# A change to a kernel

A Trainium2 kernel in raw Bass. Each change is traced through the code before it is run; then its result is given, and at the end why.

## The inputs

From the reference program:

~~~python
D_MODEL = 1024
BATCH = 1
SEQ = 256
DEPTH = 4
N_MIXERS = 3
HEAD_DIM = 64
PLE_DIM = 256
D_FF = 4 * D_MODEL
NORM_EPS = 1e-6
NEG_INF = -1e30
Q_BLOCK = 128
REL_BUCKETS = 32
REL_MAX_DIST = 128
REL_HEADS = D_MODEL // HEAD_DIM
DA_HEADS = D_MODEL // (2 * HEAD_DIM)
DA_IN = 3 * D_MODEL
NSA_HEADS = D_MODEL // HEAD_DIM
NSA_KV_GROUPS = 4
NSA_GROUP_SIZE = NSA_HEADS // NSA_KV_GROUPS
NSA_CMP_LEN = 32
NSA_CMP_STRIDE = 16
NSA_CMP_HIDDEN = 256
NSA_SEL_LEN = 64
NSA_TOP_N = 16
NSA_WINDOW = 512
NSA_Q_CHUNK = 64
NSA_FORCE_SCORE = 1e4
NSA_KV_DIM = NSA_KV_GROUPS * HEAD_DIM
NSA_IN = NSA_HEADS * HEAD_DIM + 6 * NSA_KV_DIM + 3 * NSA_HEADS
FOX_HEADS = D_MODEL // HEAD_DIM
FOX_IN = 3 * D_MODEL + FOX_HEADS
N_DA = (DEPTH + 2) // 3
N_NSA = (DEPTH + 1) // 3
N_FOX = DEPTH // 3
DEPTH_2 = 2
D_FF_2 = 2816
SSD_EXPAND = 2
SSD_D_INNER = SSD_EXPAND * D_MODEL
SSD_HEAD_DIM = 64
SSD_HEADS = SSD_D_INNER // SSD_HEAD_DIM
SSD_GROUPS = 4
SSD_HPG = SSD_HEADS // SSD_GROUPS
def setup_inputs(seed=0):
    out = dict(first_inputs(seed))
    for name, value in second_inputs(seed + 1).items():
        if name != "x":
            out[name + "_2"] = value
    return out
def setup_inputs(seed=0):
    import zlib
    import numpy as np
    out = dict(_drawn_inputs(seed))
    spreads = {}
    factors = {'da_subln': 2.905,
     'ln_ffn1_2': 8.0,
     'ln_mix_2': 7.162,
     'conv_b_2': 30.361,
     'd_skip_2': 28.112,
     'ssd_norm_2': 39.371,
     'q_lora_norm_2': 8.0,
     'kv_lora_norm_2': 8.0,
     'q_norm_2': 8.0,
     'k_norm_2': 8.0,
     'ln_ffn2_2': 8.0}
    for name, (base, spread) in spreads.items():
        noise = np.random.default_rng([zlib.crc32(name.encode()), seed]).standard_normal(out[name].shape)
        drawn = base * np.exp(spread * noise) if base else spread * noise
        out[name] = __import__('jax').numpy.asarray(drawn.astype(out[name].dtype))
    for name, factor in factors.items():
        out[name] = (out[name] * factor).astype(out[name].dtype)
    return out
~~~

## The kernel

This version passes the check below. Parts that the changes do not touch are left out, as marked.

~~~python
import math
from contextlib import ExitStack, contextmanager
import numpy as np
import concourse.bass as bass
from concourse import mybir
from concourse.alu_op_type import AluOpType as ALU
F32 = mybir.dt.float32
F32R = mybir.dt.float32r
I32 = mybir.dt.int32
ACT = mybir.ActivationFunctionType
AX = mybir.AxisListType
P = 128
D = 1024
S = 256
NT = S // P
DC = D // P
DEPTH = 4
# ... lines 18 to 21 left out
H64 = 16
NB = 32
# ... lines 24 to 32 left out
        self.eng, self.n, self.per, self.i, self.last = eng, {}, {}, None, None
        self.m = 0
    def adds(self, s, k=1):
        self.n[s] = self.n.get(s, 0) + k
        self.last = s
        return k
    def skip(self, s, k=1):
        self.n[s] = self.n.get(s, 0) + k
    def sofar(self, s, back=0):
        v = self.n.get(s, 0) - back
        if self.i is not None and self.per.get(s, 0):
            return self.i * self.per[s] + v
        return v
    def next(self, s, k=1):
        self.skip(s, k)
        return self.sofar(s)
# ... lines 49 to 111 left out
def build(nc, d, out, stop=None):
    ctx = ExitStack()
    with ctx:
        sb = lambda n, s, dt=F32: ctx.enter_context(nc.sbuf_tensor(n, s, dt))
        sem = lambda n: ctx.enter_context(nc.semaphore(n))
# ... lines 117 to 119 left out
        xT = sb("xT", [P, DC, S])
        yT = sb("yT", [P, DC, S])
        ahl = sb("ahl", [P, DC, 2, S], F32R)
        ah, al = ahl[:, :, 0, :], ahl[:, :, 1, :]
        ar = sb("ar", [P, 14336])
        ar_r = sb("ar_r", [P, 4096], F32R)
        ident = sb("ident", [P, P])
# ... lines 127 to 129 left out
        gT = sb("gT", [P, P])
        g2 = sb("g2", [P, P])
        st = sb("st", [P, S])
        sm = sb("sm", [P, 652])
        ps = ctx.enter_context(nc.psum_tensor("ps", [P, 8, 512], F32))
# ... lines 135 to 139 left out
        s_mm = sem("s_mm")
        s_md = sem("s_md")
        s_wd = sem("s_wd")
        s_in = sem("s_in")
# ... lines 144 to 147 left out
        s_ev = sem("s_ev")
        s_evd = sem("s_evd")
        s_a = sem("s_a")
        s_d = sem("s_d")
# ... lines 152 to 154 left out
        s_sq = sem("s_sq")
        s_ss = sem("s_ss")
        s_std = sem("s_std")
        s_rt = sem("s_rt")
        s_rb = sem("s_rb")
        s_rs = sem("s_rs")
        s_st = sem("s_st")
        s_un = sem("s_un")
        s_oh = sem("s_oh")
        s_ol = sem("s_ol")
# ... lines 165 to 173 left out
        s_x = sem("s_x")
        s_tp = sem("s_tp")
# ... lines 176 to 178 left out
        s_scd = sem("s_scd")
# ... lines 180 to 197 left out
        s_mixa = sem("s_mixa")
# ... lines 199 to 215 left out
        s_qd = sem("s_qd")
# ... lines 217 to 229 left out
        s_tri = sem("s_tri")
# ... lines 231 to 236 stand in the diff
            v = t[:, at:at + n]
            if len(shape) == 2:
                return v
            names = "abcd"[:len(shape) - 1]
            return v.rearrange(f"p ({' '.join(names)}) -> p {' '.join(names)}", **{c: s for c, s in zip(names[1:], shape[2:])})
        qk = view(ar, 0, [P, DC, 2, S])
        vv = view(ar, 4096, [P, NT, D])
        bias = view(ar, 6144, [P, H64, S])
# ... lines 245 to 257 left out
        std, r2 = view(sm, 608, [P, 2]), view(sm, 610, [P, 2])
        bank = lambda b: ps[:, b, :].rearrange("p (g t) -> p g t", g=2)
# ... lines 260 to 278 left out
        def sp_wide(E, w, cols, kc=DC):
# ... lines 280 to 296 left out
        def sp_glu(E, w13, w2, between=None):
# ... lines 298 to 308 left out
        def act_hi(E):
            n = E.m
            if n >= len(sizes):
                return
            E.m += 1
            if n >= NS:
                E.eng.wait_ge(*read[n - NS])
            slot = n % NS
            E.eng.wait_ge(s_raw[slot], landed[n])
            nc.scalar.activation(wh[:, slot, 0:sizes[n]], raw[:, slot, 0:sizes[n]], ACT.Copy).then_inc(s_hi, E.adds(s_hi))
        def dve_lo(E):
            n = E.m
            if n >= len(sizes):
                return
            E.m += 1
            slot = n % NS
            E.eng.wait_ge(s_hi, n + 1)
            nc.vector.tensor_tensor(wl[:, slot, 0:sizes[n]], raw[:, slot, 0:sizes[n]], wh[:, slot, 0:sizes[n]].bitcast(F32), ALU.subtract).then_inc(s_lo, E.adds(s_lo))
        def pe_block(E, cols, kc):
            n = E.m
            E.m += 1
            E.eng.wait_ge(s_lo, n + 1)
            return n, wv(wh, n % NS, cols, kc), wv(wl, n % NS, cols, kc)
        def ends(E, n, last, s):
            last.then_inc(s, E.adds(s))
            read[n] = (s, E.n[s])
        def mm3(o, wa, wb, xa, xb, start, stop):
            nc.tensor.matmul(o, wa, xa, start=start, stop=False)
            nc.tensor.matmul(o, wa, xb, start=False, stop=False)
            return nc.tensor.matmul(o, wb, xa, start=False, stop=stop)
        def pe_T(E, xa, xb, b0, s, cols=S, kc=DC, k0=0, first=True, final=True, width=S, between=None):
# ... lines 340 to 352 left out
        def pe_freeing(E, b0, s):
            n, a, b = pe_block(E, S, DC)
            for k in range(DC):
                for m in range(2):
                    c = slice(m * P, (m + 1) * P)
                    last = mm3(bank(b0)[:, m, :], a[:, k, c], b[:, k, c], ah[:, k], al[:, k], k == 0 and m == 0, k == DC - 1 and m == 1)
                if k < DC - 1:
                    last.then_inc(s_fr, E.adds(s_fr))
            ends(E, n, last, s)
# ... lines 362 to 368 left out
        def pe_wide(E, b0, s, between=None):
# ... lines 370 to 384 left out
        def pe_pair(E, b0, s, after=None, xa=ah, xb=al, first=True, final=True):
# ... lines 386 to 398 left out
        def pe_rows(E, xa, xb, out, s, cols=512, kcs=(4, 4)):
# ... lines 400 to 416 left out
        def pe_sums(E, pair, pairs, b, at=0):
            E.eng.wait_ge(s_sq, E.next(s_sq))
            for c in (2 * pair, 2 * pair + 1):
                for q in range(NT):
                    last = nc.tensor.matmul(ps[:, b, S + q:S + q + 1], sq[:, at + c, q * P:(q + 1) * P], ones[:, 0:1],
                                            start=c == 0 and q == 0, stop=c == 2 * pairs - 1 and q == 1)
            if pair == pairs - 1:
                last.then_inc(s_ss, E.adds(s_ss))
        def pe_spread(E, b, s):
            E.eng.wait_ge(s_rt, E.next(s_rt))
            for q in range(NT):
                last = nc.tensor.matmul(ps[:, b, q * P:(q + 1) * P], r2[:, q:q + 1].to_broadcast([P, P]), ident[:, :], start=True, stop=True)
            last.then_inc(s, E.adds(s))
# ... lines 430 to 451 left out
        def act_square(E, pair, src, s=s_sq):
            nc.scalar.activation(sq[:, 2 * pair:2 * pair + 2, :], src, ACT.Square).then_inc(s, E.adds(s))
        def act_std(E, nch, b):
            E.eng.wait_ge(s_ss, E.next(s_ss))
            nc.scalar.activation(std, ps[:, b, S:S + 2], ACT.Sqrt, scale=1.0 / (nch * P), bias=epsc).then_inc(s_std, E.adds(s_std))
        epsc = sm[:, 612:613]
        def dve_spread(E, b):
            E.eng.wait_ge(s_rs, E.next(s_rs))
            nc.vector.tensor_copy(st[:, :], ps[:, b, 0:S]).then_inc(s_st, E.adds(s_st))
            E.eng.wait_ge(s_st, E.sofar(s_st))
        def dve_rstd(E):
            E.eng.wait_ge(s_std, E.next(s_std))
            nc.vector.reciprocal(r2, std).then_inc(s_rt, E.adds(s_rt))
        def act_normed(E, nch, b, oh, mid=0, hi=0):
            act_std(E, nch, b)
            for _ in range(mid):
                act_hi(E)
            for c in range(nch):
                E.eng.wait_ge(s_un, E.next(s_un))
                nc.scalar.activation(oh[:, c, :], tn[:, c, :], ACT.Copy).then_inc(s_oh, E.adds(s_oh))
            for _ in range(hi):
                act_hi(E)
        def dve_normed(E, src, gcol, nch, b, oh, ol, mid=0, lo=0):
# ... lines 475 to 489 left out
        def act_scaled(E, gcol, squares=True, his=(), chunks=range(DC), freed=False):
# ... lines 491 to 503 left out
        def dve_scaled(E, gcol, c):
            E.eng.wait_ge(s_oh, E.next(s_oh))
            if gcol is None:
                nc.vector.tensor_tensor(al[:, c, :], xT[:, c, :], ah[:, c, :].bitcast(F32), ALU.subtract).then_inc(s_ol, E.adds(s_ol))
            else:
                nc.vector.scalar_tensor_tensor(out=al[:, c, :], in0=xT[:, c, :], scalar=gcol(c), in1=ah[:, c, :].bitcast(F32),
                                               op0=ALU.mult, op1=ALU.subtract).then_inc(s_ol, E.adds(s_ol))
# ... lines 511 to 514 left out
            def square(q, h):
                E.eng.wait_ge(s_mm, E.next(s_mm))
                nc.scalar.activation(sq[:, 4 * q + 2 * h:4 * q + 2 * h + 2, :], bank(4 + 2 * q + h), ACT.Square, accum_out=ssq[:, q, h:h + 1]).then_inc(s_yq, E.adds(s_yq))
# ... lines 518 to 561 left out
        def pe_rows_turned(E, held=0):
# ... lines 563 to 587 left out
        def pe_down(E, u, n, s, after=None):
# ... lines 589 to 685 left out
        def act_p_rows(E):
            E.eng.wait_ge(s_pt0, E.next(s_pt0))
            nc.scalar.activation(pT[:, :, :], bank(0), ACT.Copy).then_inc(s_pth, E.adds(s_pth))
# ... lines 689 to 695 stand in the diff
                c = slice(m * P, (m + 1) * P)
# ... lines 697 to 703 left out
# ... lines 704 to 747 stand in the diff
                E.eng.wait_ge(s_md, E.next(s_md))
                E.eng.wait_ge(s_sg, E.next(s_sg))
                nc.vector.scalar_tensor_tensor(out=w, in0=w, scalar=1.0, in1=bank(j), op0=ALU.add, op1=ALU.mult).then_inc(s_d, E.adds(s_d))
                E.eng.wait_ge(s_d, E.sofar(s_d))
                x = xT[:, 2 * j:2 * j + 2, :]
                nc.vector.scalar_tensor_tensor(out=x, in0=w, scalar=0.5, in1=x, op0=ALU.mult, op1=ALU.add).then_inc(s_x, E.adds(s_x, 2))
# ... lines 754 to 774 stand in the diff
# ... lines 775 to 798 left out
        def pe_glu(E, s_up, final=False):
# ... lines 800 to 841 left out
        def act_glu(E, final=False):
# ... lines 843 to 901 left out
        def dve_added(E, scale, gcol=None, los=(0, 0, 0, 1), s=s_x, ready=s_md, b0=4):
# ... lines 903 to 914 left out
        v4 = vv.rearrange("p q (j n) -> p q j n", n=P)
# ... lines 916 to 919 left out
        gates = view(sm, 16, [P, NT, 48])
        g6 = gates.rearrange("p q (j c b) -> p q j c b", c=2, b=3)
        COLS = ((0, P), (P, 384))
        def pe_attention(E, n, score, value, wide, last=None):
            scd, e, pc, od = (E.n.get(s, 0) for s in (s_scd, s_e, s_pc, s_od))
# ... lines 925 to 962 left out
        AHEAD = ((("k", 1),), (("v", 1), ("q", 2)), (("k", 2),), (("v", 2), ("q", 3)), (("k", 3),), (("v", 3),), (), ())
        FIRST = (("q", 0), ("k", 0), ("v", 0), ("q", 1))
        LATER = tuple(s for turn in AHEAD for s in turn)
        def pe_strip(E, kind, b, m, blk):
# ... lines 967 to 969 left out
            for k in range(DC):
                if kind == "v":
                    last = mm3(o, ah[:, k, c], al[:, k, c], wa[:, k, :], wb[:, k, :], m == 0 and k == 0, m == 1 and k == DC - 1)
                else:
                    last = mm3(o, wa[:, k, c], wb[:, k, c], ah[:, k], al[:, k], m == 0 and k == 0, m == 1 and k == DC - 1)
            if m:
# ... lines 976 to 984 stand in the diff
            for c in range(2):
# ... lines 986 to 992 stand in the diff
# ... lines 993 to 1011 left out
            def begun(s):
                E.eng.wait_ge(s_ev, evicted[s] - 1)
                blk = pe_block(E, S, DC)
                pe_strip(E, s[0], 7, 0, blk)
                return blk
# ... lines 1017 to 1023 stand in the diff
                turn(j)
                if j + 1 == n and last is not None:
# ... lines 1026 to 1029 left out
                if len(AHEAD[j]) > 1:
                    blk = begun(AHEAD[j][1])
                    pe_strip(E, AHEAD[j][1][0], 7, 1, blk)
            for s in (s_e, s_pc, s_od):
# ... lines 1034 to 1039 stand in the diff
                for c in range(2):
                    for q, (a, b) in enumerate(COLS):
# ... lines 1042 to 1047 left out
            def square(j):
                E.eng.wait_ge(s_od, E.next(s_od))
                if E.seen(s_hn, 1):
                    E.eng.wait_ge(s_hn, E.sofar(s_hn, 1))
                for q in range(NT):
                    act = nc.scalar.activation(osq[:, j % 2, q, :], o4[:, q, j, :], ACT.Square, accum_out=hs[:, 8 * q + j:8 * q + j + 1])
                act.then_inc(s_hn, E.adds(s_hn))
# ... lines 1055 to 1072 left out
        def dve_attention(E, n, kind, scale, table, wide=64, strips=False):
# ... lines 1074 to 1089 left out
            def out(j):
# ... lines 1091 to 1103 left out
                if wide == P:
                    dst = orow.rearrange("p q (j c n) -> p c q j n", c=2, n=P)[:, :, :, j % 4, :]
# ... lines 1106 to 1147 left out
        def pe_turn(E, src, ready, step=0):
# ... lines 1149 to 1154 left out
        def pe_turn_half(n):
            def early(E):
                def last(od):
                    E.eng.wait_ge(s_od, od + n - 4)
                    for b in range(2):
                        pe_turn_bank(E, b, orow)
                return last
# ... lines 1162 to 1166 left out
        def act_turn(E, scale=1.0, oh=None):
# ... lines 1168 to 1174 left out
        def dve_turn(E, scale=1.0, oh=None, ol=None):
# ... lines 1176 to 1183 left out
        xrow = orow
        grow = view(ar, 2048, [P, P])
        g2row = view(ar, 2176, [P, P])
        lrow = view(ar, 11008, [P, 512])
        lprod = view(ar, 11520, [P, 2, 2, 64])
        rel = view(sm, 144, [P, H64])
        crev = view(ar, 3088, [P, 512])
        brow = view(ar, 13312, [P, 512])
# ... lines 1192 to 1200 left out
        n2 = at
# ... lines 1202 to 1205 left out
        bfc = view(sm, 126, [P, 1])
# ... lines 1207 to 1214 stand in the diff
                e.dma_start(g2row[at:at + n, :], flat(d[name]).rearrange("(r n) -> r n", n=P)).then_inc(s_gn, 16)
            e.dma_start(rel[0:NB, :], d["rel_bias"]).then_inc(s_gn, 16)
            e.dma_start(crev[0:NB + 1, :], d["c_rev"]).then_inc(s_gn, 16)
# ... lines 1218 to 1242 left out
        def act_flip(E, half):
            for b in range(4):
                at = 8 * half + 2 * b
                E.eng.wait_ge(s_tp, E.next(s_tp))
                last = nc.scalar.activation(bias[:, at:at + 2, :], bank(2 + b), ACT.Copy)
            last.then_inc(s_mixa, E.adds(s_mixa))
        def pe_start(E):
            E.eng.wait_ge(s_in, n_in)
# ... lines 1251 to 1288 stand in the diff
            nc.vector.tensor_tensor(lprod[:, :, :, :], lv[:, :, :, 0, :], lv[:, :, :, 1, :], ALU.mult).then_inc(s_d, E.adds(s_d))
            E.eng.wait_ge(E.last, E.sofar(E.last))
            nc.vector.tensor_reduce(lsum[:, :, :], lprod[:, :, :, :], AX.X, ALU.add).then_inc(s_mix, E.adds(s_mix))
        def dve_lam_end(E):
            E.eng.wait_ge(s_mixa, E.next(s_mixa, 2))
            for n, layer in enumerate(DA_L):
                nc.vector.tensor_scalar(lamn[:, n:n + 1], lsum[:, n, 1:2], lsum[:, n, 0:1], -LAM_INIT[layer], ALU.subtract, ALU.add).then_inc(s_d, E.adds(s_d))
                nc.vector.tensor_scalar(subl[:, n:n + 1], g2[:, n:n + 1], 1.0 - LAM_INIT[layer], None, ALU.mult).then_inc(s_d, E.adds(s_d))
        g1 = lambda layer, which: (lambda c: gT[:, (layer * 4 + which) * DC + c:(layer * 4 + which) * DC + c + 1])
        gg = lambda name, layer, n: (lambda c: g2[:, G2[name] + layer * n + c:G2[name] + layer * n + c + 1])
        def sp_qkv(E, w, between=None, narrow=None):
# ... lines 1300 to 1307 left out
        def pe_first(E, b):
            blk = pe_block(E, S, DC)
            for m in range(2):
# ... lines 1311 to 1340 stand in the diff
            act_strip(E, "q", 1, 7)
# ... lines 1342 to 1344 left out
        def act_subln(E):
            E.eng.wait_ge(s_hn, E.sofar(s_hn))
            nc.scalar.activation(hs[:, :], hs[:, :], ACT.Sqrt, scale=1.0 / P, bias=epsc).then_inc(s_mixa, E.adds(s_mixa))
# ... lines 1348 to 1363 left out
        fx = view(ar, 10240, [P, S])
# ... lines 1365 to 1373 left out
        def pe_narrow(E, cols, kc, xa, xb, b, s):
# ... lines 1375 to 1377 left out
            for k in range(kc):
                c = slice(k * cols, k * cols + P)
# ... lines 1380 to 1411 stand in the diff
            act_attention(E, 8, False, True)
            act_turn(E)
        def dve_fox(E):
            nc.vector.tensor_tensor(fpk, ident[:, 0:16:2], ident[:, 32:48:2], ALU.add).then_inc(s_d, E.adds(s_d))
            for at in (65, 97):
                E.eng.wait_ge(s_d, E.sofar(s_d))
                nc.vector.tensor_tensor(fpk, fpk, ident[:, at:at + 16:2], ALU.add).then_inc(s_d, E.adds(s_d))
# ... lines 1419 to 1427 stand in the diff
            nc.vector.tensor_tensor(fm[h, :], fm[h, :], fn[h, :], ALU.subtract).then_inc(s_d, E.adds(s_d))
# ... lines 1429 to 1442 left out
        qn = lambda c: qk[:, c, 0, :]
        vsel = view(ar, 4096, [P, NT, DC, 64])
# ... lines 1445 to 1450 stand in the diff
        gur = view(ar, 11264, [P, 2, S])
        kcT = view(sm, 160, [P, 60])
# ... lines 1453 to 1457 left out
        def sp_nsa(E):
# ... lines 1459 to 1468 left out
            for h in range(2):
                v = wv(raw, E.m % NS, 512, 4)
                src = w[512 * h:512 * h + 512, :].rearrange("(k p) n -> p k n", p=P)
# ... lines 1472 to 1480 stand in the diff
                E.eng.wait_ge(s_op, E.next(s_op))
                E.eng.wait_ge(s_ev, ev + n + 1)
                for h in range(2):
                    blk, a, b = pe_block(E, S, DC)
# ... lines 1485 to 1490 stand in the diff
                for m in range(2):
                    last = nc.tensor.transpose(ps[:, n, 64 * m:64 * m + 60], gur[0:60, n, m * P:(m + 1) * P], ident[0:60, 0:60])
            last.then_inc(s_tp, E.adds(s_tp))
            E.eng.wait_ge(s_ev, ev + 7)
# ... lines 1495 to 1505 left out
            for g in range(4):
                for k in range(2):
# ... lines 1508 to 1513 stand in the diff
                    last = nc.tensor.matmul(ps[:, 5 + h % 2, a:a + NCMP], qn(h // 2)[lo, q * P:(q + 1) * P], kcT[lo, h // 4::4], start=True, stop=True)
            last.then_inc(s_mixp, E.adds(s_mixp))
            E.eng.wait_ge(s_ev, ev + 11)
# ... lines 1517 to 1520 left out
            for q in range(NT):
# ... lines 1522 to 1529 left out
                E.eng.wait_ge(s_mixa, E.next(s_mixa))
                for g in range(4):
                    last = nc.tensor.matmul(ps[:, 6 + g // 2, (g % 2) * S:(g % 2) * S + S], pcT[:, g, :], vbd[:, g, :, :].rearrange("p h n -> p (h n)"), start=True, stop=True)
# ... lines 1533 to 1542 stand in the diff
                for g in range(4):
                    src = ps[64 * (g % 2):64 * (g % 2) + 64, v, S * (g // 2):S * (g // 2) + S]
                    nc.scalar.activation(dst[0:64, g, :], src, ACT.Copy)
                    last = nc.scalar.activation(dst[64:P, g, 0:S - 1], src[:, 1:S], ACT.Copy)
# ... lines 1547 to 1553 stand in the diff
                nc.scalar.activation(gah[n], gat, ACT.Copy).then_inc(s_uh, E.adds(s_uh))
# ... lines 1555 to 1583 left out
            nc.scalar.activation(pc[:, :, 0:NCMP], pc[:, :, 0:NCMP], ACT.Exp).then_inc(s_mixa, E.adds(s_mixa))
            E.skip(s_mix)
            act_hi(E)
            for q in range(NT):
                E.eng.wait_ge(s_mm, E.next(s_mm))
# ... lines 1589 to 1595 stand in the diff
                E.eng.wait_ge(s_mixp, E.next(s_mixp))
                nc.scalar.activation(pcT[:, :, :], ps[:, 5, :].rearrange("p (g n) -> p g n", g=4), ACT.Copy).then_inc(s_mixa, E.adds(s_mixa))
                E.skip(s_mixp)
                E.skip(s_mix)
# ... lines 1600 to 1611 stand in the diff
                    last = nc.vector.tensor_scalar(gat[:, a, :].rearrange("p (n g) -> p n g", g=4), src, g2[:, col:col + 1], None, ALU.add)
# ... lines 1613 to 1615 left out
                nc.vector.tensor_tensor(gal[v], gat, gah[v].bitcast(F32), ALU.subtract).then_inc(s_op, E.adds(s_op))
# ... lines 1617 to 1663 left out
            nc.vector.tensor_tensor(p15, p15, csm[:, :].unsqueeze(2).to_broadcast([P, 32, NCMP]), ALU.mult).then_inc(s_mix, E.adds(s_mix))
            dve_lo(E)
            dve_lo(E)
            for q in range(NT):
                E.skip(s_mixa)
# ... lines 1669 to 1674 stand in the diff
# ... lines 1675 to 1996 left out
            def square(g, q):
                E.eng.wait_ge(s_gt, eight + 2 * g + q + 1)
                nc.scalar.activation(zt[:, q, :], xs[:, q, g, :], ACT.Square, accum_out=ssum[:, q, g:g + 1]).then_inc(s_s2, 1)
# ... lines 2000 to 2311 left out
            def gate(j):
                if j:
                    E.eng.wait_ge(s_sg, sg + j)
                pe_T(E, ah, al, 7, s_mm)
# ... lines 2316 to 2392 left out
            def gate(b):
                E.eng.wait_ge(s_mm, E.next(s_mm))
                nc.scalar.activation(ge2[b][:, :, :], bank(7), ACT.Tanh, scale=0.5).then_inc(s_sg, E.adds(s_sg))
                act_hi(E)
# ... lines 2397 to 2629 left out
        def _(eng):
# ... lines 2631 to 2645 left out
# ... lines 2646 to 2653 stand in the diff
        def _(eng):
            E = Track(eng)
            pe_start(E)
            for layer in range(DEPTH):
# ... lines 2658 to 2661 left out
                else:
# ... lines 2663 to 2669 stand in the diff
                raise ValueError(f"{E.m} blocks used, {len(sizes)} loaded")
# ... lines 2671 to 2682 stand in the diff
# ... lines 2683 to 2687 left out
# ... lines 2688 to 2694 stand in the diff
                raise ValueError(f"{E.m} blocks rounded, {len(sizes)} loaded")
# ... lines 2696 to 2716 stand in the diff
# ... lines 2717 to 2719 left out
# ... lines 2720 to 2726 stand in the diff
# ... lines 2727 to 2746 left out
~~~

## The check

Each version is built for the chip and then run in the instruction-level simulator with its race detector on. The run must end, and the outputs must be finite and agree with the reference within bounds. A version can fail by a data race, a semaphore race, a deadlock, NaN or inf, wrong values, a read of memory that it has not written, or a refusal by the build. The simulator fills memory that was never written with NaN and refuses most reads of bytes that still belong to an earlier tile.

## Change 1, to the kernel above

~~~diff
--- before.py
+++ after.py
@@ -231,6 +231,9 @@
         s_xr = sem("s_xr")
         s_xt = sem("s_xt")
         s_fr = sem("s_fr")
+        s_qk = sem("s_qk")
+        s_ng = sem("s_ng")
+        s_x0 = sem("s_x0")
         scratch = nc.dram_tensor("bias_rows", [H64, 512], F32, kind="Internal").ap()
         def view(t, at, shape):
             n = math.prod(shape[1:])
@@ -689,7 +692,7 @@
         def dve_p_rows(E):
             E.eng.wait_ge(s_pth, E.next(s_pth))
             nc.vector.tensor_tensor(pTl[:, :, :], bank(0), pT[:, :, :].bitcast(F32), ALU.subtract).then_inc(s_ptl, E.adds(s_ptl))
-        def pe_ple(E, normed):
+        def pe_ple(E):
             E.eng.wait_ge(s_ptl, E.next(s_ptl))
             n, a, b = pe_block(E, D, 2)
             for m in range(DC):
@@ -704,44 +707,24 @@
             pe_pair(E, 4, s_mm, lambda k: pe_rows_later(E, k))
             E.skip(s_sg, 4)
             pe_T(E, ah, al, 6, s_mm)
-            if normed:
-                pe_sums(E, 0, 4, 0)
-            if normed:
-                pe_T(E, ah, al, 7, s_mm)
-                for b in range(1, 4):
-                    pe_sums(E, b, 4, 0)
-                pe_spread(E, 3, s_rb)
-            else:
-                pe_freeing(E, 7, s_mm)
-        def act_ple(E, normed, gcol=None):
+            pe_freeing(E, 7, s_mm)
+        def act_ple(E, gcol):
             act_hi(E)
             def gate(j):
                 E.eng.wait_ge(s_mm, E.next(s_mm))
                 nc.scalar.activation(sg[:, 2 * j:2 * j + 2, :], bank(4 + j), ACT.Tanh, scale=0.5).then_inc(s_sg, E.adds(s_sg))
-            def square(j):
-                if normed:
-                    E.eng.wait_ge(s_x, E.next(s_x, 2))
-                    act_square(E, j, xT[:, 2 * j:2 * j + 2, :])
             gate(0)
             gate(1)
             act_hi(E)
-            square(0)
-            square(1)
             act_hi(E)
             gate(2)
-            if normed:
-                act_hi(E)
-                square(2)
-                gate(3)
-                square(3)
-            else:
-                act_hi(E)
-                act_scaled(E, gcol, chunks=range(0, 4), freed=True)
-                gate(3)
-                act_scaled(E, gcol, chunks=range(4, DC - 1), freed=True)
-                act_scaled(E, gcol, chunks=range(DC - 1, DC))
-                act_hi(E)
-        def dve_ple(E, gcol=None):
+            act_hi(E)
+            act_scaled(E, gcol, chunks=range(0, 4), freed=True)
+            gate(3)
+            act_scaled(E, gcol, chunks=range(4, DC - 1), freed=True)
+            act_scaled(E, gcol, chunks=range(DC - 1, DC))
+            act_hi(E)
+        def dve_ple(E, gcol):
             dve_lo(E)
             def add(j):
                 w = sg[:, 2 * j:2 * j + 2, :]
@@ -754,21 +737,15 @@
             add(0)
             add(1)
             dve_lo(E)
-            if gcol is None:
-                dve_lo(E)
-                add(2)
-                dve_lo(E)
-                add(3)
-            else:
-                add(2)
-                dve_lo(E)
-                for c in range(4):
-                    dve_scaled(E, gcol, c)
-                add(3)
-                for c in range(4, DC):
-                    dve_scaled(E, gcol, c)
-                dve_lo(E)
-                dve_lo(E)
+            add(2)
+            dve_lo(E)
+            for c in range(4):
+                dve_scaled(E, gcol, c)
+            add(3)
+            for c in range(4, DC):
+                dve_scaled(E, gcol, c)
+            dve_lo(E)
+            dve_lo(E)
         tg = view(ar, 12288, [P, 2, 2, S])
         gr = view(ar, 13312, [P, 2, 2, S])
         fin = view(ar, 4096, [P, NT, D])
@@ -976,9 +953,41 @@
                 ends(E, n, last, s_mm)
         def act_strip(E, kind, i, b):
             E.eng.wait_ge(s_mm, E.next(s_mm))
-            dst = vv[:, :, S * i:S * i + S] if kind == "v" else qk[:, 2 * i:2 * i + 2, "qk".index(kind), :]
-            nc.scalar.activation(dst, bank(b), ACT.Copy).then_inc(s_ev, E.adds(s_ev))
+            if kind == "v":
+                for q in range(NT):
+                    last = nc.scalar.activation(vv[:, q, S * i:S * i + S], bank(b)[:, q, :], ACT.Copy, scale=r2[:, q:q + 1])
+                last.then_inc(s_ev, E.adds(s_ev))
+            else:
+                nc.scalar.activation(qk[:, 2 * i:2 * i + 2, "qk".index(kind), :], bank(b), ACT.Copy).then_inc(s_ev, E.adds(s_ev))
             act_hi(E)
+        def pool_times_root(E, x):
+            nc.gpsimd.tensor_tensor(x, x, st[:, :].unsqueeze(1).to_broadcast([P, x.shape[1], S]), ALU.mult).then_inc(s_qk, E.adds(s_qk))
+        def pool_strips(E, narrow=False):
+            E.eng.wait_ge(s_st, E.next(s_st))
+            for n, (kind, i) in enumerate(FIRST + LATER):
+                if n == 2 and narrow:
+                    E.skip(s_ev)
+                E.skip(s_ev)
+                if kind != "v":
+                    E.eng.wait_ge(s_ev, E.sofar(s_ev))
+                    pool_times_root(E, qk[:, 2 * i:2 * i + 2, "qk".index(kind), :])
+        def pool_nsa(E):
+            E.eng.wait_ge(s_st, E.next(s_st))
+            for v in range(2):
+                E.eng.wait_ge(s_ev, E.next(s_ev))
+                dst = kk[v].rearrange("p g a b -> p g (a b)")
+                lo, up = dst[0:64], dst[64:P, :, 0:S - 1]
+                nc.gpsimd.tensor_tensor(lo, lo, st[0:64, :].unsqueeze(1).to_broadcast([64, 4, S]), ALU.mult)
+                nc.gpsimd.tensor_tensor(up, up, st[64:P, 1:S].unsqueeze(1).to_broadcast([64, 4, S - 1]), ALU.mult).then_inc(s_qk, E.adds(s_qk))
+            E.skip(s_ev)
+            for j in range(4):
+                E.eng.wait_ge(s_ev, E.next(s_ev))
+                pool_times_root(E, qk[:, 2 * j:2 * j + 2, 0, :])
+            E.skip(s_ev, 2)
+            for v in range(2):
+                E.eng.wait_ge(s_ev, E.next(s_ev))
+                pool_times_root(E, qk.rearrange("p (g v) a t -> p g v a t", v=2)[:, :, v, 1, :])
+            E.skip(s_ev, 2)
         def pe_scores(E, score, j, scd):
             if j >= 2:
                 E.eng.wait_ge(s_scd, scd + j - 1)
@@ -986,7 +995,7 @@
                 for q, (a, b) in enumerate(COLS):
                     mm = score(j, c, slice(q * P, (q + 1) * P), slice(0, b - a), ps[:, 2 * (j % 2) + c, a:b])
             mm.then_inc(s_sc, E.adds(s_sc))
-        def pe_attention_strips(E, score, value, wide, ev, scd, last=None):
+        def pe_attention_strips(E, score, value, wide, ev, scd, qk0, last=None):
             n, e, pc, od = 8, *(E.n.get(s, 0) for s in (s_e, s_pc, s_od))
             evicted = {s: ev + k + 1 for k, s in enumerate(FIRST + LATER)}
             def turn(j):
@@ -1017,7 +1026,7 @@
             for j in range(n):
                 if j + 1 < n:
                     if j % 2:
-                        E.eng.wait_ge(s_ev, evicted["k", (j + 1) // 2])
+                        E.eng.wait_ge(s_qk, qk0 + 2 * ((j + 1) // 2) + 2)
                     pe_scores(E, score, j + 1, scd)
                 if AHEAD[j]:
                     blk = begun(AHEAD[j][0])
@@ -1034,6 +1043,7 @@
                 E.skip(s, n)
             E.skip(s_scd, n)
             E.skip(s_ev, len(LATER))
+            E.skip(s_qk, n)
         def act_attention(E, n, squares=False, strips=False):
             def exps(j):
                 E.eng.wait_ge(s_mx, E.next(s_mx))
@@ -1207,8 +1217,9 @@
         cmaskv = view(sm, 220, [P, NT, 16])
         cw2k, cw2v = view(sm, 256, [P, 2, 64]), view(sm, 384, [P, 2, 64])
         def sp_first(E):
+            E.eng.dma_start(xrow[:, :, :], d["x"][0].rearrange("(q p) n -> p q n", p=P)).then_inc(s_in, 16)
+        def act_first(E):
             e = E.eng
-            e.dma_start(xrow[:, :, :], d["x"][0].rearrange("(q p) n -> p q n", p=P)).then_inc(s_in, 16)
             e.dma_start(ident[:, :], d["c_ident"]).then_inc(s_in, 16)
             e.dma_start(grow[:, :], flat(d["norm_g"]).rearrange("(r n) -> r n", n=P)).then_inc(s_gn, 16)
             for name, at, n in packs:
@@ -1251,38 +1262,58 @@
             for b in range(4):
                 for c in (2 * b, 2 * b + 1):
                     for q in range(NT):
-                        o = ps[:, b, (c % 2) * S + q * P:(c % 2) * S + (q + 1) * P]
+                        o = ps[:, 4 + b, (c % 2) * S + q * P:(c % 2) * S + (q + 1) * P]
                         last = nc.tensor.transpose(o, xrow[:, q, c * P:(c + 1) * P], ident[:, :])
                 last.then_inc(s_tp, E.adds(s_tp))
             E.eng.wait_ge(s_gn, n_gn)
             E.eng.wait_ge(s_g, E.next(s_g))
-            nc.tensor.transpose(ps[:, 4, 0:P], grow[:, :], ident[:, :])
-            nc.tensor.transpose(ps[:, 4, P:P + n2], g2row[0:n2, :], ident[0:n2, 0:n2]).then_inc(s_tp, E.adds(s_tp))
-            nc.tensor.matmul(ps[0:H64, 5, :], rel[0:NB + 1, :], crev[0:NB + 1, :], start=True, stop=True).then_inc(s_tp, E.adds(s_tp))
-            for b in range(4):
-                pe_sums(E, b, 4, 6)
-            pe_spread(E, 7, s_rb)
-            E.skip(s_ev, 4)
+            nc.tensor.transpose(ps[:, 2, 0:P], grow[:, :], ident[:, :])
+            nc.tensor.transpose(ps[:, 2, P:P + n2], g2row[0:n2, :], ident[0:n2, 0:n2]).then_inc(s_tp, E.adds(s_tp))
+            nc.tensor.matmul(ps[0:H64, 3, :], rel[0:NB + 1, :], crev[0:NB + 1, :], start=True, stop=True).then_inc(s_tp, E.adds(s_tp))
             E.skip(s_mix)
             E.skip(s_mixa, 2)
-        def act_start(E):
+        def pe_chunks(E, b0, s):
+            n, a, b = pe_block(E, S, DC)
+            for m in range(2):
+                c = slice(m * P, (m + 1) * P)
+                for k in range(DC):
+                    if m == 0:
+                        E.eng.wait_ge(s_ol, E.next(s_ol))
+                    last = mm3(bank(b0)[:, m, :], a[:, k, c], b[:, k, c], ah[:, k], al[:, k], m == 0 and k == 0, m == 1 and k == DC - 1)
+            ends(E, n, last, s)
+        def act_start(E, gcol):
+            E.skip(s_tp, 4)
+            E.eng.wait_ge(s_tp, E.next(s_tp))
+            nc.scalar.activation(gT[:, :], ps[:, 2, 0:P], ACT.Copy)
+            nc.scalar.activation(g2[:, 0:n2], ps[:, 2, P:P + n2], ACT.Copy).then_inc(s_a, E.adds(s_a))
+            act_hi(E)
+            E.eng.wait_ge(s_tp, E.next(s_tp))
+            nc.scalar.activation(brow[0:H64, :], ps[0:H64, 3, :], ACT.Copy).then_inc(s_mixa, E.adds(s_mixa))
+            E.eng.wait_ge(s_a, E.sofar(s_a))
+            for c in range(DC):
+                E.eng.wait_ge(s_x0, c // 2 + 1)
+                nc.scalar.activation(ah[:, c, :], xT[:, c, :], ACT.Copy, scale=gcol(c)).then_inc(s_oh, E.adds(s_oh))
+            act_hi(E)
             for b in range(4):
-                E.eng.wait_ge(s_tp, E.next(s_tp))
-                act_square(E, b, bank(b))
-                nc.scalar.activation(xT[:, 2 * b:2 * b + 2, :], bank(b), ACT.Copy).then_inc(s_ev, E.adds(s_ev))
-            E.eng.wait_ge(s_tp, E.next(s_tp))
-            nc.scalar.activation(gT[:, :], ps[:, 4, 0:P], ACT.Copy)
-            nc.scalar.activation(g2[:, 0:n2], ps[:, 4, P:P + n2], ACT.Copy).then_inc(s_a, E.adds(s_a))
-            E.eng.wait_ge(s_tp, E.next(s_tp))
-            nc.scalar.activation(brow[0:H64, :], ps[0:H64, 5, :], ACT.Copy).then_inc(s_mixa, E.adds(s_mixa))
+                act_square(E, b, xT[:, 2 * b:2 * b + 2, :], s_qd if b < 3 else s_sq)
+            act_hi(E)
+            act_hi(E)
         def act_lam(E):
             E.eng.wait_ge(s_mix, E.next(s_mix))
             nc.scalar.activation(lsum[:, :, :], lsum[:, :, :], ACT.Exp).then_inc(s_mixa, E.adds(s_mixa))
-        def dve_start(E):
+        def dve_start(E, gcol):
             nc.vector.memset(ones[:, :], 1.0)
             nc.vector.memset(epsc, EPS)
             nc.vector.memset(rel[NB:NB + 1, :], 1.0).then_inc(s_g, E.adds(s_g))
+            for b in range(4):
+                E.eng.wait_ge(s_tp, b + 1)
+                nc.vector.tensor_copy(xT[:, 2 * b:2 * b + 2, :], bank(4 + b)).then_inc(s_x0, E.adds(s_x0))
+            dve_lo(E)
             E.eng.wait_ge(s_a, 1)
+            for c in range(DC):
+                dve_scaled(E, gcol, c)
+            for _ in range(3):
+                dve_lo(E)
         def dve_lam(E):
             E.eng.wait_ge(s_const, n_const)
             lv = lrow.rearrange("p (l a b n) -> p l a b n", l=2, a=2, b=2)
@@ -1311,30 +1342,45 @@
                 pe_strip(E, "vq"[b - 6], b, m, blk)
         hs = view(sm, 128, [P, 16])
         osq = view(ar, 13056, [P, 2, NT, P])
+        def pe_value_strip(E, b):
+            pe_added_sums(E, 3, 3)
+            blk = pe_block(E, S, DC)
+            pe_strip(E, "v", b, 0, blk)
+            pe_spread(E, 3, s_rs)
+            pe_strip(E, "v", b, 1, blk)
         def pe_da(E, layer):
-            ev, scd = E.n.get(s_ev, 0), E.n.get(s_scd, 0)
+            ev, scd, qk0 = E.n.get(s_ev, 0), E.n.get(s_scd, 0), E.n.get(s_qk, 0)
             score = pe_scores_heads(lambda j: qk[:, j, 1, :])
-            pe_pair(E, 0, s_mm)
-            pe_first(E, 6)
+            if layer == 0:
+                pe_chunks(E, 0, s_mm)
+                pe_T(E, ah, al, 1, s_mm)
+            else:
+                pe_pair(E, 0, s_mm)
+            pe_value_strip(E, 6)
+            E.eng.wait_ge(s_st, E.next(s_st))
             if layer == 0:
                 pe_flip(E, 0)
                 pe_first(E, 7)
                 pe_flip(E, 1)
-                E.eng.wait_ge(s_ev, ev + 2)
+                E.eng.wait_ge(s_qk, qk0 + 2)
                 pe_scores(E, score, 0, scd)
                 E.eng.wait_ge(s_mixa, E.next(s_mixa))
             else:
-                E.eng.wait_ge(s_ev, ev + 2)
+                blk = pe_block(E, S, DC)
+                pe_strip(E, "q", 7, 0, blk)
+                E.eng.wait_ge(s_qk, qk0 + 2)
                 pe_scores(E, score, 0, scd)
-                pe_first(E, 7)
+                pe_strip(E, "q", 7, 1, blk)
             E.skip(s_ev, 4)
-            pe_attention_strips(E, score, lambda j, c, t: v4[:, t, j, :], P, ev, scd)
+            pe_attention_strips(E, score, lambda j, c, t: v4[:, t, j, :], P, ev, scd, qk0)
             E.skip(s_mixa)
             pe_held(32, 7)
             pe_turn(E, orow, s_mix, 1)
         def act_da(E, layer):
+            act_std(E, DC, 3)
             act_strip(E, "q", 0, 0)
             act_strip(E, "k", 0, 1)
+            E.eng.wait_ge(s_rs, E.next(s_rs))
             act_strip(E, "v", 0, 6)
             if layer == 0:
                 act_flip(E, 0)
@@ -1380,32 +1426,37 @@
                 last = mm3(ps[:, b, 0:S], wh[:, n % NS, c], wl[:, n % NS, c], xa[:, k], xb[:, k], k == 0, k == kc - 1)
             ends(E, n, last, s)
         def pe_fox(E):
-            ev, scd = E.n.get(s_ev, 0) + 1, E.n.get(s_scd, 0)
+            ev, scd, qk0 = E.n.get(s_ev, 0) + 1, E.n.get(s_scd, 0), E.n.get(s_qk, 0)
             score = pe_scores_heads(lambda j: qk[:, j, 1, :], True)
             pe_pair(E, 0, s_mm)
+            pe_added_sums(E, 3, 3)
             pe_narrow(E, 16, 8, ah, al, 2, s_mm)
+            pe_spread(E, 3, s_rs)
             pe_first(E, 6)
+            E.eng.wait_ge(s_st, E.next(s_st))
             pe_first(E, 7)
             E.skip(s_ev, 5)
             E.skip(s_mix)
             E.skip(s_mixa)
-            E.eng.wait_ge(s_ev, ev + 2)
+            E.eng.wait_ge(s_qk, qk0 + 2)
             E.eng.wait_ge(s_go, E.next(s_go))
             early, late = pe_turn_half(8)
             pe_scores(E, score, 0, scd)
-            pe_attention_strips(E, score, lambda j, c, t: v4[:, t, j, 64 * c:64 * c + 64], 64, ev, scd, early(E))
+            pe_attention_strips(E, score, lambda j, c, t: v4[:, t, j, 64 * c:64 * c + 64], 64, ev, scd, qk0, early(E))
             late(E)
         def act_forget(E):
             E.eng.wait_ge(s_mm, E.next(s_mm))
-            nc.scalar.activation(fx[0:H64, :], ps[0:H64, 2, 0:S], ACT.Identity, bias=bfc[0:H64, :]).then_inc(s_ev, E.adds(s_ev))
+            nc.scalar.activation(fx[0:H64, :], ps[0:H64, 2, 0:S], ACT.Copy).then_inc(s_ev, E.adds(s_ev))
             act_hi(E)
             E.eng.wait_ge(s_mix, E.next(s_mix))
             nc.scalar.activation(fn[0:H64, :], fn[0:H64, :], ACT.Exp).then_inc(s_a, E.adds(s_a))
             E.eng.wait_ge(E.last, E.sofar(E.last))
             nc.scalar.activation(fn[0:H64, :], fn[0:H64, :], ACT.Ln, bias=1.0).then_inc(s_mixa, E.adds(s_mixa))
         def act_fox(E):
+            act_std(E, DC, 3)
             act_strip(E, "q", 0, 0)
             act_strip(E, "k", 0, 1)
+            E.eng.wait_ge(s_rs, E.next(s_rs))
             act_forget(E)
             act_strip(E, "v", 0, 6)
             act_strip(E, "q", 1, 7)
@@ -1419,9 +1470,16 @@
             nc.vector.tensor_scalar(fcl[:, :], mask[:, :], 0.0, None, ALU.mult)
             E.eng.wait_ge(s_d, E.sofar(s_d))
             nc.vector.tensor_copy(fsel[:, :, :], fpk.unsqueeze(2).to_broadcast([P, 8, P])).then_inc(s_d, E.adds(s_d))
-            for _ in range(3):
+            dve_rstd(E)
+            dve_lo(E)
+            dve_spread(E, 3)
+            for _ in range(2):
                 dve_lo(E)
             h = slice(0, H64)
+            nc.vector.tensor_tensor(fx[h, :], fx[h, :], st[h, :], ALU.mult).then_inc(s_d, E.adds(s_d))
+            E.eng.wait_ge(s_d, E.sofar(s_d))
+            nc.vector.tensor_scalar(fx[h, :], fx[h, :], bfc[h, :], None, ALU.add).then_inc(s_d, E.adds(s_d))
+            E.eng.wait_ge(s_d, E.sofar(s_d))
             nc.vector.tensor_scalar(fm[h, :], fx[h, :], 0.0, None, ALU.min).then_inc(s_d, E.adds(s_d))
             nc.vector.scalar_tensor_tensor(out=fn[h, :], in0=fx[h, :], scalar=-1.0, in1=fx[h, :], op0=ALU.mult, op1=ALU.min).then_inc(s_mix, E.adds(s_mix))
             E.eng.wait_ge(s_mixa, E.next(s_mixa))
@@ -1445,6 +1503,7 @@
         vwin = view(ar, 5120, [P, NT, DC, 64])
         kk = [view(ar, 10240, [P, 4, 16, 16]), view(ar, 11264, [P, 4, 16, 16])]
         yf = yT[:, :, :].rearrange("p c t -> p (c t)")
+        nr2 = view(sm, 128, [P, 2])
         gat = yf[:, 0:960].rearrange("p (a n) -> p a n", a=16)
         gu, gz, ge = (yf[:, 960 + 240 * k:1200 + 240 * k].rearrange("p (v m n) -> p v m n", v=2, m=2) for k in range(3))
         fwd = ar_fwd = view(ar, 12544, [P, 480])
@@ -1472,9 +1531,11 @@
                 load(E, [(v[:, :, 256 * n:256 * n + 256], src[:, :, 1792 + 512 * n:2048 + 512 * n]) for n in range(2)], BLK)
             sp_downs(E, d["nsa_w_out"][0])
         def pe_nsa(E):
-            ev = E.n.get(s_ev, 0)
+            ev, qk0 = E.n.get(s_ev, 0), E.n.get(s_qk, 0)
             pe_pair(E, 0, s_mm)
+            pe_added_sums(E, 3, 3)
             pe_rows(E, ah, al, lambda q: ps[:, 2, 64 * q:64 * q + 48], s_mm, cols=48, kcs=(8,))
+            pe_spread(E, 3, s_rs)
             for j in range(4):
                 pe_T(E, ah, al, 4 + j, s_mm)
             for n in range(2):
@@ -1485,6 +1546,7 @@
                     for k in range(DC):
                         last = mm3(ps[0:60, n, 0:S], gah[n][:, 8 * h + k], gal[n][:, 8 * h + k], a[:, k, :], b[:, k, :], h == 0 and k == 0, h == 1 and k == DC - 1)
                     ends(E, blk, last, s_mm if h else s_wd)
+            E.eng.wait_ge(s_st, E.next(s_st))
             pe_T(E, ah, al, 3, s_mm)
             E.eng.wait_ge(s_ev, ev + 9)
             for n in range(2):
@@ -1508,6 +1570,7 @@
                     last = nc.tensor.matmul(ps[0:NCMP, 1, 64 * g:64 * g + 64], ge[:, 1, k, g::4], cw2v[:, k, :], start=k == 0, stop=k == 1)
             last.then_inc(s_mixp, E.adds(s_mixp))
             E.eng.wait_ge(s_mixa, E.next(s_mixa, 3))
+            E.eng.wait_ge(s_qk, qk0 + 6)
             for q in range(NT):
                 for h in range(H64):
                     lo, a = slice(64 * (h % 2), 64 * (h % 2) + 64), (q * 8 + h // 2) * 16
@@ -1533,10 +1596,13 @@
                 last.then_inc(s_mixp, E.adds(s_mixp))
             E.skip(s_mix)
             early, late = pe_turn_half(16)
+            E.eng.wait_ge(s_qk, qk0 + 8)
+            E.skip(s_qk, 8)
             pe_attention(E, 16, pe_scores_heads(lambda j: qk[:, 2 * (j % 8 // 2) + j // 8, 1, :]),
                          lambda j, c, t: (vsel if j < 8 else vwin)[:, t, j % 8, :], 64, early(E))
             late(E)
         def act_nsa(E):
+            act_std(E, DC, 3)
             for v in range(2):
                 E.eng.wait_ge(s_mm, E.next(s_mm))
                 dst = kk[v].rearrange("p g a b -> p g (a b)")
@@ -1547,7 +1613,11 @@
                 last.then_inc(s_ev, E.adds(s_ev))
                 act_hi(E)
             E.eng.wait_ge(s_mm, E.next(s_mm, NT))
-            nc.scalar.activation(gates[:, :, :], ps[:, 2, 0:P].rearrange("p (q n) -> p q n", q=NT)[:, :, 0:48], ACT.Exp, scale=-1.0).then_inc(s_ev, E.adds(s_ev))
+            E.eng.wait_ge(s_ng, E.next(s_ng))
+            for q in range(NT):
+                last = nc.scalar.activation(gates[:, q, :], ps[:, 2, 64 * q:64 * q + 48], ACT.Exp, scale=nr2[:, q:q + 1])
+            last.then_inc(s_ev, E.adds(s_ev))
+            E.eng.wait_ge(s_rs, E.next(s_rs))
             act_hi(E)
             for n in range(2):
                 E.eng.wait_ge(s_u, E.next(s_u))
@@ -1589,7 +1659,7 @@
                 for v, dst in enumerate((vsel, vwin)):
                     for r in range(2):
                         last = nc.scalar.activation(dst[:, q].rearrange("p (g r) n -> p g r n", r=2)[:, :, r, :],
-                                                    ps[:, 3 + q, S * v:S * v + S].rearrange("p (g n) -> p g n", g=4), ACT.Copy)
+                                                    ps[:, 3 + q, S * v:S * v + S].rearrange("p (g n) -> p g n", g=4), ACT.Copy, scale=r2[:, q:q + 1])
                 last.then_inc(s_ev, E.adds(s_ev))
             act_hi(E)
             for q in range(NT):
@@ -1600,12 +1670,18 @@
             act_attention(E, 16)
             act_turn(E)
         def dve_nsa(E):
-            for _ in range(3):
+            dve_rstd(E)
+            E.eng.wait_ge(s_rt, E.sofar(s_rt))
+            nc.vector.tensor_scalar(nr2, r2, -1.0, None, ALU.mult).then_inc(s_ng, E.adds(s_ng))
+            dve_lo(E)
+            dve_spread(E, 3)
+            for _ in range(2):
                 dve_lo(E)
             nc.vector.tensor_scalar(gates[:, :, :], gates[:, :, :], 1.0, None, ALU.add).then_inc(s_d, E.adds(s_d))
             E.eng.wait_ge(E.last, E.sofar(E.last))
             nc.vector.reciprocal(gates[:, :, :], gates[:, :, :]).then_inc(s_d, E.adds(s_d))
             for v in range(2):
+                E.eng.wait_ge(s_qk, E.next(s_qk))
                 for a in range(16):
                     src = kk[v][:, :, a // 8:a // 8 + NCMP, 2 * (a % 8)].rearrange("p g n -> p n g")
                     col = G2["nsa_cmp_pe"] + 16 * v + a
@@ -1669,6 +1745,7 @@
                 E.skip(s_mixp)
                 E.eng.wait_ge(s_mixp, E.next(s_mixp))
                 nc.vector.tensor_copy(orow[:, q, :].rearrange("p (b n) -> p b n", b=2), ps[:, 6:8, :]).then_inc(s_mix, E.adds(s_mix))
+            E.skip(s_qk, 6)
             dve_attention(E, 16, "nsa", 0.125, True)
             dve_turn(E)
         xs = view(ar, 0, [P, NT, 4, 512])
@@ -2646,8 +2723,14 @@
         def _(eng):
             E = Track(eng)
             pool_start(E)
-            for _ in range(DEPTH):
+            for layer in range(DEPTH):
                 pool_added(E, 3)
+                if layer == 1:
+                    pool_nsa(E)
+                else:
+                    pool_strips(E, layer == 2)
+                pool_added(E, 3)
+                E.skip(s_st)
             for _ in range(2 * DEPTH2):
                 pool_added(E, 3)
         @block.tensor
@@ -2663,7 +2746,7 @@
                     pe_fox(E)
                 pe_outs(E)
                 pe_mlp(E)
-                pe_ple(E, layer + 1 < DEPTH)
+                pe_ple(E)
             for layer in range(DEPTH2):
                 pe_second(E, layer)
             if E.m != len(sizes):
@@ -2671,12 +2754,10 @@
         @block.scalar
         def _(eng):
             E = Track(eng)
-            act_start(E)
-            act_normed(E, DC, 6, ah, mid=2, hi=2)
+            act_first(E)
+            act_start(E, g1(0, 0))
             act_lam(E)
             for layer in range(DEPTH):
-                if layer:
-                    act_normed(E, DC, 0, ah, hi=1)
                 if layer % 3 == 0:
                     act_da(E, layer)
                     act_subln(E)
@@ -2688,7 +2769,7 @@
                 act_rows_post(E, g1(layer, 2), True, 3)
                 act_mlp(E)
                 act_rows_post(E, None, False, 0)
-                act_ple(E, layer + 1 < DEPTH, gg("ln_ffn1_2", 0, 8))
+                act_ple(E, g1(layer + 1, 0) if layer + 1 < DEPTH else gg("ln_ffn1_2", 0, 8))
             for layer in range(DEPTH2):
                 act_second(E, layer)
             if E.m != len(sizes):
@@ -2696,21 +2777,22 @@
         @block.vector
         def _(eng):
             E = Track(eng)
-            dve_start(E)
-            dve_normed(E, xT, g1(0, 0), DC, 7, ah, al, mid=2, lo=2)
+            dve_start(E, g1(0, 0))
             dve_lam(E)
             for layer in range(DEPTH):
-                if layer:
-                    dve_normed(E, xT, g1(layer, 0), DC, 3, ah, al, lo=1)
                 if layer % 3 == 0:
                     lamL[0] = layer // 3
-                    for _ in range(3):
+                    dve_rstd(E)
+                    dve_lo(E)
+                    dve_spread(E, 3)
+                    for _ in range(2):
                         dve_lo(E)
                     if layer == 0:
                         dve_lam_end(E)
                         E.skip(s_rows, 16)
                         E.eng.wait_ge(s_mixa, E.next(s_mixa, 2))
                     dve_attention(E, 8, "da", 0.125, True, P, True)
+                    E.skip(s_qk, 8)
                     dve_subln(E)
                     dve_turn(E, lambda c: subl[:, layer // 3:layer // 3 + 1])
                 elif layer == 1:
@@ -2720,7 +2802,7 @@
                 dve_rows_post(E, g1(layer, 1), g1(layer, 2), 3)
                 dve_mlp(E)
                 dve_rows_post(E, g1(layer, 3), None, 0)
-                dve_ple(E, None if layer + 1 < DEPTH else gg("ln_ffn1_2", 0, 8))
+                dve_ple(E, g1(layer + 1, 0) if layer + 1 < DEPTH else gg("ln_ffn1_2", 0, 8))
             for layer in range(DEPTH2):
                 dve_second(E, layer)
             if E.m != len(sizes):
~~~

### Trace

1. Hunks in order.
 - New semaphores s_qk, s_ng, s_x0.
 - pe_ple/act_ple/dve_ple keep only the freeing branch: ah, al, bank 7, s_fr.
 - act_strip scales v by r2. New pool_times_root, pool_strips and pool_nsa work in place on qk and kk with st.
 - pe_attention_strips waits on s_qk and skips n of it.
 - The first DMAs are split between the SP and ACT queues. x transposes move to banks 4-7, gains to bank 2, rel to bank 3.
 - pe_chunks is new; act_start and dve_start build ah and al without the norm.
 - pe_value_strip, and pe_da, pe_fox and pe_nsa, place sums and spread in bank 3.
 - fox moves bfc to Vector. nsa adds nr2 (sm 128:130) and scales gates, kk, qk, vsel and vwin.
 - Pool runs two pool_added per layer with the strip work between. act_normed and dve_normed calls go.

2. Is the algebra kept? q and k have tokens on the free axis and are multiplied by st. v has tokens on partitions; `bank(b)[:, q, :]` with `scale=r2[:, q:q + 1]` is [P,256] with a [P,1] scale. In fox, fx is multiplied by st and bfc is then added, so the bias is not scaled. Gates need exp(-r*g), and nr2 = -r2. The upper half of kk is shifted by one token (`src[:, 1:S]`), and Pool uses `st[64:P, 1:S]` over 255 columns. vsel and vwin take r2. Values close.

3. Start, semaphore values. Transposes raise s_tp to 1..4 for banks 4-7, gains give 5, rel gives 6. Vector waits `b + 1` = 1..4. ACT does `E.skip(s_tp, 4)`, then waits 5 and 6. ACT reads xT chunk c after s_x0 >= c//2+1: chunk 0 needs 1, chunk 4 needs 3, chunk 7 needs 4. It reads gT after its own s_a wait. Vector waits s_a 1 and s_oh 1..8, and s_oh already follows s_x0. pe_chunks takes s_ol 1..8 at m == 0. The four s_ev increments and the PE skip of 4 leave together.

4. Do banks collide at the start? Sums enter bank 3 after brow was copied; that copy precedes ah on ACT, then s_oh, al and s_ol reach PE. Bank 6 is rewritten by the v strip after Vector's copy of it, through the same chain. epsc and ones precede s_g, which PE waits on before s_tp 5. No collision.

5. Could the weight pipeline stall? act_start has 1+1+2 = 4 act_hi; dve_start has 1+3 = 4 dve_lo; the old mid=2, hi=2 also gave 4. act_ple now has 5, and was 4 plus one in act_normed; dve_ple likewise 5. At layer 0 PE uses two blocks before the sums and a third for v, all ready. Spread needs only v's third block. In fox, narrow is the third block, and Vector's dve_lo before dve_spread does not depend on s_rs. In nsa, rows is the third. No cycle appears.

6. s_qk order is q0, k0, q1, k1, q2, k2, q3, k3 = 1..8. At j = 1 PE waits qk0 + 4 (q1, k1), at j = 3 +6, at j = 5 +8. The first score waits +2. Skip is n = 8. Pool's s_ev skips give 12 per strip layer, 13 with narrow at n == 2 (forget lies between k0 and v0 on ACT, matching). For nsa, 2+1+4+2+2+2 = 13, consistent with PE's ev+7, +9, +11. PE there waits qk0 + 6 (2 kk, 4 q) and +8. Vector skips 8 in layer 0, then takes 2 and skips 6.

7. Bank 3 between spread and reuse: Vector reads cols 0:256. In pe_da `E.eng.wait_ge(s_st, E.next(s_st))` stands before pe_flip (banks 2-5) and scores; fox has it before pe_first(7) and scores, nsa before `pe_T(E, ah, al, 3, s_mm)`. The mlp raises s_st once more, as Pool's `E.skip(s_st)` says; whether PE counts that one is in left-out lines. At layer 0 the value is 1 on both sides. Likewise ACT's s_rs count in the mlp is not printed, but r2 is ordered anyway: the v strip's s_mm follows pe_spread, which waited s_rt. In nsa s_ng orders it.

8. Is st overwritten while Pool reads? The next dve_spread is in the mlp, after PE waited qk0 + 8 and the attention ended. v3, the last v strip that ACT scales by r2, is also before the mlp. nr2 shares sm 128 with hs, used only in da layers.

9. fx on Vector: the third dve_lo waits for the act_hi in act_forget that follows the fx activation, so fx is written. Each in-place step waits s_d. In nsa the third act_hi follows the gates activation in the same way.

10. pool_nsa's first tensor_tensor carries no increment. The Trainium skill's GPSIMD page says completion is for all eight cores and that each core takes its next instruction only after its own share; so the second's increment covers the first. All Pool operands are SBUF fp32.

11. ple in every layer: chunks 0..6 wait s_fr, raised 7 times; chunk 7 follows gate(3), whose s_mm is freeing's end. s_x is 8 per layer, matching eight scaled chunks instead of four waits of 2. PE's next pair in bank 0 presumably waits s_ol, and add(0), add(1), add(2) precede the first dve_scaled. Bank 3 is touched after the pair, after add(3). pool_added now runs twice per layer, matching squares from act_scaled and the start's three s_qd and one s_sq.

12. No fault is found. The riskiest access is PE's rewrite of bank 3 against dve_spread's read, closed by the s_st wait, with PE's count across the mlp unseen. The forecast is a pass.

Verdict before the run: it passes the check (chance of passing: 77 in 100).

### Result

The version passed the check. It also gave the right result on a Trainium2 chip.

## Why change 1 passed

A near version failed with a data race:

~~~text
PsumBankConflict: PSUM bank conflict (core 0): DVE READ(ps) and the earlier Activation READ(ps) both use PSUM bank 4, partitions 0-31, and nothing orders them: the earlier instruction is Activation instruction #26 and engine DVE is only synchronized with Activation instructions through #17.
Prior Instruction I-21226 : ACT Activation out=[dt.float32@ar_set:[[14336, 128], [1, 512]]] in=[dt.float32@ps_set+2048:[[4096, 128], [1, 512]], 0, 1, 0] func=ActivationFunctionType.Square  update:S[s_qd]++1
[cut]
~~~

From that version to this one:

~~~diff
--- before.py
+++ after.py
@@ -1292,8 +1292,9 @@
             E.eng.wait_ge(s_a, E.sofar(s_a))
             for c in range(DC):
-                nc.scalar.activation(ah[:, c, :], bank(4 + c // 2)[:, c % 2, :], ACT.Copy, scale=gcol(c)).then_inc(s_oh, E.adds(s_oh))
+                E.eng.wait_ge(s_x0, c // 2 + 1)
+                nc.scalar.activation(ah[:, c, :], xT[:, c, :], ACT.Copy, scale=gcol(c)).then_inc(s_oh, E.adds(s_oh))
             act_hi(E)
             for b in range(4):
-                act_square(E, b, bank(4 + b), s_qd if b < 3 else s_sq)
+                act_square(E, b, xT[:, 2 * b:2 * b + 2, :], s_qd if b < 3 else s_sq)
             act_hi(E)
             act_hi(E)
@@ -1305,15 +1306,13 @@
             nc.vector.memset(epsc, EPS)
             nc.vector.memset(rel[NB:NB + 1, :], 1.0).then_inc(s_g, E.adds(s_g))
+            for b in range(4):
+                E.eng.wait_ge(s_tp, b + 1)
+                nc.vector.tensor_copy(xT[:, 2 * b:2 * b + 2, :], bank(4 + b)).then_inc(s_x0, E.adds(s_x0))
             dve_lo(E)
             E.eng.wait_ge(s_a, 1)
             for c in range(DC):
-                E.eng.wait_ge(s_oh, E.next(s_oh))
-                nc.vector.scalar_tensor_tensor(out=al[:, c, :], in0=bank(4 + c // 2)[:, c % 2, :], scalar=gcol(c), in1=ah[:, c, :].bitcast(F32),
-                                               op0=ALU.mult, op1=ALU.subtract).then_inc(s_ol, E.adds(s_ol))
-            dve_lo(E)
-            for b in range(4):
-                nc.vector.tensor_copy(xT[:, 2 * b:2 * b + 2, :], bank(4 + b)).then_inc(s_x0, E.adds(s_x0))
-            dve_lo(E)
-            dve_lo(E)
+                dve_scaled(E, gcol, c)
+            for _ in range(3):
+                dve_lo(E)
         def dve_lam(E):
             E.eng.wait_ge(s_const, n_const)
~~~

The easiest place to break was the start. Banks 4-7 hold the transposed x, and both ScalarE and VectorE need it. In this version only VectorE reads those banks. It waits `E.eng.wait_ge(s_tp, b + 1)`, copies `bank(4 + b)` into xT and raises s_x0. ScalarE waits `E.eng.wait_ge(s_x0, c // 2 + 1)` and reads xT in SBUF. Its squares read xT too, and `dve_scaled` reads xT.

In the near version, the ScalarE copies, the ScalarE squares and VectorE's subtraction all read the banks. The message names a ScalarE Square at ps_set+2048, which is 4 × 512, so bank 4, with update s_qd: the b = 0 square. The eight copies and one `act_hi` stand before it. If each is one instruction, #17 is the c = 0 copy. The DVE read is then likely the c = 0 `scalar_tensor_tensor`, which had waited only for the first s_oh. Nothing ordered it with the later square.

The deciding rule is that two engines may not use one PSUM bank and quadrant unordered, reads against reads included. It comes from the message and from the Trainium skill's PSUM page. On the chip, this version gave the right result; no chip run of the near version is shown.

The trace in hindsight. The forecast was right. Step 3 decided it, with "ACT reads xT chunk c after s_x0 >= c//2+1". Its values recount correctly: 1 for chunk 0, 3 for chunk 4, 4 for chunk 7. Step 4 tested bank reuse by PE but never set ScalarE reads against VectorE reads, which is the near version's fault; step 12 ranked bank 3 riskiest instead.



Step 7 (s_st across the mlp), step 8 (next `dve_spread`, use of hs), step 9 (equal block counts on both engines) and step 11 (waits in `act_scaled`, "presumably waits s_ol") rested on left-out lines. The pass settles these doubts for the checker. In step 10, the operands of each Pool `tensor_tensor` start together, and the two halves of kk are disjoint.

To carry over. When a change lets ScalarE and VectorE both take data straight from PSUM, check every pair of their accesses per bank, reads against reads included, and find the wait that orders each pair. A wait on an earlier ScalarE instruction does not cover a later one.
